# A change to a kernel

A Trainium2 kernel in Tile. Each change is traced through the code before it is run; then its result is given, and at the end why.

## The inputs

From the reference program:

~~~python
D_MODEL = 2048
BATCH = 1
SEQ = 512
DEPTH = 1
EPS = 1e-6
HEAD_DIM = 128
GLA_HEADS = 4
GLA_DK = 64
GLA_DV = 128
GLA_GATE_RANK = 16
GLA_TAU = 16.0
GLA_CHUNK = 64
DIL_HEADS = 12
DIL_PATTERNS = ((128, 1), (512, 4), (2048, 16))
ROPE_THETA = 500000.0
ROPE_DIM = HEAD_DIM // 4
MASK_VALUE = -1e30
PEER_HEADS = 8
PEER_NKEYS = 128
PEER_NEXPERTS = PEER_NKEYS * PEER_NKEYS
PEER_QDIM = 256
PEER_TOPK = 16
PEER_TOKEN_BLOCK = 128
GLA_QK_W = GLA_HEADS * GLA_DK
GLA_V_W = GLA_HEADS * GLA_DV
DIL_W = DIL_HEADS * HEAD_DIM
MIX_W = GLA_V_W + DIL_W
IN_SPLITS = (GLA_QK_W, GLA_QK_W, GLA_V_W, GLA_GATE_RANK, GLA_GATE_RANK, GLA_V_W, DIL_W, DIL_W, DIL_W)
IN_W = sum(IN_SPLITS)
kernel_name = 'hybrid_gla_dilated_peer_encoder'
_drawn_inputs = setup_inputs
def setup_inputs(seed: int = 0) -> dict:
    key = jax.random.key(seed)
    ks = jax.random.split(key, 16)
    f32 = jnp.float32
    def nrm(k, shape, scale):
        return jax.random.normal(k, shape, f32) * scale
    def gain(k, shape):
        return 1.0 + 0.02 * jax.random.normal(k, shape, f32)
    L = DEPTH
    return {
        'x': nrm(ks[0], (BATCH, SEQ, D_MODEL), 1.0),
        'norm1_g': gain(ks[1], (L, D_MODEL)),
        'w_in': nrm(ks[2], (L, D_MODEL, IN_W), D_MODEL ** -0.5),
        'gla_up_f': nrm(ks[3], (L, GLA_GATE_RANK, GLA_QK_W), GLA_GATE_RANK ** -0.5),
        'gla_bias_f': nrm(ks[4], (L, GLA_QK_W), 0.1),
        'gla_up_b': nrm(ks[5], (L, GLA_GATE_RANK, GLA_QK_W), GLA_GATE_RANK ** -0.5),
        'gla_bias_b': nrm(ks[6], (L, GLA_QK_W), 0.1),
        'gla_out_g': gain(ks[7], (L, GLA_V_W)),
        'q_norm_g': gain(ks[8], (L, HEAD_DIM)),
        'k_norm_g': gain(ks[9], (L, HEAD_DIM)),
        'w_out': nrm(ks[10], (L, MIX_W, D_MODEL), MIX_W ** -0.5),
        'norm2_g': gain(ks[11], (L, D_MODEL)),
        'peer_w_query': nrm(ks[12], (L, D_MODEL, PEER_HEADS * PEER_QDIM), D_MODEL ** -0.5),
        'peer_sub_keys': nrm(ks[13], (L, PEER_HEADS, 2, PEER_NKEYS, PEER_QDIM // 2), (PEER_QDIM // 2) ** -0.5),
        'peer_down': nrm(ks[14], (L, PEER_NEXPERTS, D_MODEL), D_MODEL ** -0.5),
        'peer_up': nrm(ks[15], (L, PEER_NEXPERTS, D_MODEL), PEER_HEADS ** -0.5),
    }
def setup_inputs(seed=0):
    import zlib
    import numpy as np
    out = dict(_drawn_inputs(seed))
    spreads = {}
    factors = {'gla_bias_f': 3.024,
     'gla_bias_b': 2.943,
     'gla_out_g': 12.24,
     'q_norm_g': 6.661,
     'k_norm_g': 5.796,
     'norm2_g': 10.897}
    for name, (base, spread) in spreads.items():
        noise = np.random.default_rng([zlib.crc32(name.encode()), seed]).standard_normal(out[name].shape)
        drawn = base * np.exp(spread * noise) if base else spread * noise
        out[name] = jnp.asarray(drawn.astype(out[name].dtype))
    for name, factor in factors.items():
        out[name] = (out[name] * factor).astype(out[name].dtype)
    return out
~~~

## The kernel

This version passes the check below. Parts that the changes do not touch are left out, as marked.

~~~python
from contextlib import ExitStack
import numpy as np
import concourse.bass as bass
import concourse.tile as tile
from concourse import mybir
from concourse._compat import with_exitstack
from concourse.masks import make_identity
F32 = mybir.dt.float32
F32R = mybir.dt.float32r
BF16 = mybir.dt.bfloat16
I32 = mybir.dt.int32
U32 = mybir.dt.uint32
AF = mybir.ActivationFunctionType
OP = mybir.AluOpType
AX = mybir.AxisListType
PSUM = bass.MemoryType.PSUM
DRAM = bass.MemoryType.DRAM
S = 512
D = 2048
NT = D // 128
NB = S // 128
DENSE = 384
DB = DENSE // 128
EPS = 1e-6
NK = 128
SLOTS = 128
LOW = -3.4e38
# ... lines 28 to 31 left out
        self.src, self.lo_engine = [], []
        self.loaded, self.split = [], []
        self.at = 0
    def add(self, src, lo_engine=None):
# ... lines 36 to 55 left out
    def next(self):
        n = self.at
        self.load(n + self.raw)
        self.halve(n + 1 + min(self.ahead, n))
        self.at += 1
        r = self.split[n]
        self.split[n] = None
        return r
@with_exitstack
def layer(ctx, tc, A, out_t, out_g):
    nc = tc.nc
    ctx.enter_context(tc.manual_schedule())
    def pool(stack, name, bufs=1, **kw):
        if kw.get("space") is not DRAM:
            kw["reuse_waits"] = "tile"
        return stack.enter_context(tc.tile_pool(name=name, bufs=bufs, **kw))
    def copy(out, in_, scale=None):
        if scale is None:
            nc.scalar.copy(out, in_)
        else:
            nc.scalar.activation(out, in_, AF.Copy, scale=scale)
    def split(hi, lo, src):
        nc.scalar.copy(hi, src)
        nc.vector.tensor_tensor(lo, src, hi.bitcast(F32), op=OP.subtract)
    def mm3(out, sh, sl, mh, ml, first, last):
        nc.tensor.matmul(out, sh, mh, start=first, stop=False)
        nc.tensor.matmul(out, sh, ml, start=False, stop=False)
        nc.tensor.matmul(out, sl, mh, start=False, stop=last)
# ... lines 84 to 91 stand in the diff
    ident = const.tile([128, 128], F32, name="ident")
    plan = {}
    clock = [0]
    def at(n, f, *a):
        assert n >= clock[0], (n, clock[0])
        plan.setdefault(n, []).append((f, a))
    def tick():
        for f, a in plan.pop(clock[0], []):
# ... lines 100 to 105 left out
    small = pool(front, "small", 3)
    nc.scalar.preload_act_table_set("natural_log_exp_and_others")
    def rsqrt(ss, n, scale, extra=1.0):
        var = small.tile([128, n], F32, name=f"rs_v{n}")
        nc.vector.tensor_scalar(var, ss, scale, EPS, op0=OP.mult, op1=OP.add)
        r = small.tile([128, n], F32, name=f"rs_r{n}")
        nc.scalar.activation(r, var, AF.Ln)
        nc.scalar.activation(r, r, AF.Exp, scale=-0.5)
        t = small.tile([128, n], F32, name=f"rs_t{n}")
        nc.vector.tensor_tensor(t, var, r, op=OP.mult)
        nc.vector.tensor_tensor(t, t, r, op=OP.mult)
        nc.vector.tensor_scalar(t, t, -0.5, 1.5, op0=OP.mult, op1=OP.add)
        o = small.tile([128, n], F32, name=f"rs_o{n}")
        if extra == 1.0:
            nc.vector.tensor_tensor(o, r, t, op=OP.mult)
        else:
            nc.vector.scalar_tensor_tensor(o, r, extra, t, op0=OP.mult, op1=OP.mult)
        return o
    ones = small.tile([128, 128], F32, name="ones", bufs=1)
    def broadcast(bank, r, nb, out):
        for t in range(nb):
            dg = small.tile([128, 128], F32, name="dg", bufs=2)
            nc.vector.tensor_scalar(dg, ident, r[:, t:t + 1], None, op0=OP.mult)
            nc.tensor.matmul(bank[:, t * 128:(t + 1) * 128], ones, dg, start=True, stop=True)
        copy(out, bank[:, :nb * 128])
    work = front.enter_context(ExitStack())
    wp = pool(work, "wp")
    ws = Stream(nc, wp, "w", 4, 3, 1)
# ... lines 134 to 145 left out
    def pj():
        return ps.tile([128, 512], F32, name="pj", tag="pj", bufs=5)
    def pa():
        return ps.tile([128, 512], F32, name="pa", tag="pa", bufs=3)
    out_stage = front.enter_context(ExitStack())
    with ExitStack() as st:
        s_x = st.enter_context(ExitStack())
        xp = pool(s_x, "xp")
        xh = xp.tile([128, NT, S], F32R, name="xh")
        xl = xp.tile([128, NT, S], F32R, name="xl")
        r1 = xp.tile([128, NB], F32, name="r1")
        rb = xp.tile([128, S], F32, name="rb")
        with ExitStack() as s2:
            ld = pool(s2, "ld", side="right")
# ... lines 160 to 166 stand in the diff
            nc.vector.memset(ones, 1.0)
            sq = ld.tile([128, S], F32, name="sq")
            def x_split(q):
                for a in range(2):
                    dt = 2 * q + a
# ... lines 172 to 188 stand in the diff
                wh, wl = ws.next()
                for a in range(2):
                    dt = 2 * q + a
# ... lines 192 to 200 stand in the diff
                wh, wl = ws.next()
                for a in range(2):
                    dt = 2 * q + a
                    for t in range(NB):
                        ts = slice(t * 128, t * 128 + 128)
                        mm3(o[t], xh[:, dt, ts], xl[:, dt, ts], wh[:, a, :], wl[:, a, :], dt == 0, dt == NT - 1)
                if q == 7:
                    done(o)
                tick()
        with ExitStack() as s2:
# ... lines 211 to 223 left out
            nc.gpsimd.dma_start(og, A["out_g"][0:1, :].to_broadcast([128, 512]))
            keep = gl.tile([128, S], F32, name="keep")
            nc.gpsimd.memset(keep, 1.0)
            nc.gpsimd.memset(keep.rearrange("p (n c) -> p n c", c=64)[:, :, 0:1], 0.0)
            sts = []
            for i in range(4):
                s_ = gl.tile([128, 128], F32, name=f"st{i}")
# ... lines 231 to 241 stand in the diff
            on = None
            G = {}
            def gate1(ct, d):
                rows = slice(32 * d, 32 * d + 16)
                bias = gb[:, d, ct:ct + 1]
                z = pa()
                nc.tensor.matmul(z, up[rows, ct * 128:(ct + 1) * 128], gd[rows, :], start=True, stop=True)
# ... lines 249 to 277 left out
            def gate3(ct, d):
                g = G[ct, d]
                qi, ki, rest = g["qi"], g["ki"], g["rest"]
                dec = gl.tile([128, 8], F32, name=f"dec{ct}{d}")
# ... lines 282 to 286 left out
            def gate4(ct, d):
# ... lines 288 to 291 left out
                kn = gl.tile([128, NB, 128], F32, name=f"kn{ct}{d}")
                copy(kn.rearrange("p t c -> p (t c)"), kt)
                g["kn"] = kn
            def states(ct, d):
                g = G[ct, d]
                sb = gl.tile([128, 8, 128], F32, name=f"sb{ct}{d}")
# ... lines 298 to 315 stand in the diff
                    t, h = divmod(u, 4)
                    ct, hp = divmod(h, 2)
                    ts = slice(t * 128, (t + 1) * 128)
                    cs = slice(hp * 64, hp * 64 + 64)
                    sc = pa()
                    for d in range(2):
                        nc.tensor.matmul(sc[:, d * 128:(d + 1) * 128], G[ct, d]["ki"][cs, ts], G[ct, d]["qi"][cs, ts],
# ... lines 323 to 325 left out
            def heads_out(units):
                nonlocal on
                if on is None:
                    on = gl.tile([128, NB, 4, 128], F32, name="on", tag="qk")
                for u in units:
                    t, h = divmod(u, 4)
                    ct, hp = divmod(h, 2)
                    cs = slice(hp * 64, hp * 64 + 64)
# ... lines 334 to 345 left out
                    jk = gl.tile([128, 128], F32, name="jk", bufs=2)
# ... lines 347 to 376 left out
            def done(o):
# ... lines 378 to 384 left out
        with ExitStack() as s2:
            ap = pool(s2, "at", side="right")
            cm = ap.tile([128, NB, S], BF16, name="cm")
            cb = ap.tile([128, NB, S], BF16, name="cb")
            rope = ap.tile([128, 2, NB, 16], F32, name="rope")
            gq = ap.tile([128, 2, 128], F32, name="gq")
            def constants():
                nc.gpsimd.dma_start(rope, A["rope"])
# ... lines 393 to 399 stand in the diff
            qn, tt, pt, prs, sms, ots = {}, {}, {}, {}, {}, {}
            def take(w):
                def f(o):
                    for t in range(NB):
                        n = ap.tile([128, 4, 128], F32, name="qn", bufs=4)
                        copy(n.rearrange("p h c -> p (h c)"), o[t], r1[:, t:t + 1])
                        qn[w, t] = n
                return f
            def normed(w, ts):
                for t in ts:
# ... lines 410 to 418 stand in the diff
                                                       op0=OP.mult, op1=OP.mult)
                    cs_ = rope[:, 0, t:t + 1, :].to_broadcast([128, 4, 16])
                    sn_ = rope[:, 1, t:t + 1, :].to_broadcast([128, 4, 16])
                    x1, x2 = n[:, :, 0:16], n[:, :, 16:32]
                    tm = small.tile([128, 4, 4, 16], F32, name="rt", bufs=2)
                    nc.gpsimd.tensor_tensor(tm[:, 0], x1, cs_, op=OP.mult)
# ... lines 425 to 429 left out
            def turned(w, ts):
# ... lines 431 to 438 left out
            def weigh(us):
                qt, kt = tt[0], tt[1]
                sc = {}
                for u in us:
                    h, t = divmod(u, NB)
                    sc[u] = pa()
# ... lines 445 to 452 stand in the diff
                    nc.scalar.activation(prs[u], prs[u], AF.Exp, bias=sms[u][:, 1:2])
                for u in us:
                    nc.vector.scalar_tensor_tensor(prs[u], prs[u], 1.0, cm[:, u % NB, :], op0=OP.mult, op1=OP.mult,
                                                   accum_out=sms[u][:, 2:3])
                for u in us:
                    nc.vector.reciprocal(sms[u][:, 3:4], sms[u][:, 2:3])
                    nc.vector.tensor_scalar(prs[u], prs[u], sms[u][:, 3:4], None, op0=OP.mult)
            def turn(us):
                for u in us:
# ... lines 462 to 468 stand in the diff
            def mix_load():
                for c in range(4):
                    mt[c] = ap.tile([128, S], F32, name="qn", bufs=4)
                    nc.gpsimd.dma_start(mt[c], mix_d[:, c, :])
            def mix_split(k):
# ... lines 474 to 476 left out
                else:
                    g, c = divmod(k, 2)
                    cs = slice(2 * c, 2 * c + 2)
                    split(mh[g][:, cs, :], ml[g][:, cs, :], mt[-g][:, cs, :])
            def out_granule(o, q):
                wh, wl = ws.next()
                for a in range(2):
                    k, kk = divmod(2 * q + a, 4)
                    f, l = q + a == 0, q == 7 and a == 1
                    for c in range(4):
                        cs = slice(c * 128, c * 128 + 128)
# ... lines 488 to 490 left out
            def mixed(g, us):
                vv = tt[2]
                for u in us:
# ... lines 494 to 505 left out
                    if t == NB - 1:
                        nc.scalar.dma_start(mix_d[:, 4 + 4 * g + h, :], ots[h])
            constants()
            take(0)(q0)
            for g in range(3):
# ... lines 511 to 527 stand in the diff
                else:
                    at(e + 5, mix_load)
                def done(o):
                    tt[2] = ap.tile([128, NB, 512], F32, name="vv")
                    for t in range(NB):
                        copy(tt[2][:, t, :], o[t], r1[:, t:t + 1])
                proj_n(done)
# ... lines 535 to 538 left out
            for q in range(4):
                mh.append(mp.tile([128, 4, S], F32R, name=f"mh{q}"))
                ml.append(mp.tile([128, 4, S], F32R, name=f"ml{q}"))
# ... lines 542 to 553 stand in the diff
                    mixed(2, range(6 + 3 * q, min(16, 9 + 3 * q)))
# ... lines 555 to 562 stand in the diff
    rg = gn.tile([128, 1], F32, name="rg")
    xhl = pool(ctx, "xhl", side="right")
    yh = xhl.tile([128, NT, DENSE], F32R, name="yh")
    yl = xhl.tile([128, NT, DENSE], F32R, name="yl")
    sg = small.tile([128, 4], F32, name="sg", bufs=1)
# ... lines 568 to 599 stand in the diff
        o = [pj() for _ in range(5)]
        for q in range(8):
            out_granule(o, q)
            if q < 4:
                scaled(4 * g - 4 + q)
        residual(g, o)
# ... lines 606 to 612 stand in the diff
    ga = slot.tile([128, SLOTS], F32, name="ga")
# ... lines 614 to 620 stand in the diff
        gh = qp.tile([128, NT, 128], F32R, name="gh")
        gl_ = qp.tile([128, NT, 128], F32R, name="gl")
        sk = qp.tile([128, 16, NK], F32, name="sk")
        nc.gpsimd.dma_start(sk, A["subk"])
        io = qp.tile([128, 16], F32, name="io")
# ... lines 626 to 635 stand in the diff
                nc.tensor.transpose(b[:, c * 128:(c + 1) * 128], xn[:, dt * 128:(dt + 1) * 128], ident)
            nc.scalar.copy(gh[:, 4 * q:4 * q + 4, :].rearrange("p a b -> p (a b)"), b)
            nc.vector.tensor_tensor(gl_[:, 4 * q:4 * q + 4, :].rearrange("p a b -> p (a b)"), b,
                                    gh[:, 4 * q:4 * q + 4, :].bitcast(F32).rearrange("p a b -> p (a b)"),
                                    op=OP.subtract)
        def rstd2():
            b = pa()
            for t in range(DB):
                nc.tensor.matmul(b[:, t:t + 1], sq[:, t * 128:(t + 1) * 128], ones[:, 0:1], start=True, stop=True)
            r = rsqrt(b[:, :DB], DB, 1.0 / D)
            broadcast(pa(), r, DB, rb2)
            s1 = small.tile([128, 1], F32, name="sg1")
            nc.vector.tensor_reduce(s1, sg, axis=AX.X, op=OP.add)
            nc.vector.tensor_copy(rg, rsqrt(s1, 1, 1.0 / D))
        class TopK:
            def __init__(self, t, g, sc):
# ... lines 652 to 686 stand in the diff
                nc.vector.tensor_scalar(sh[:, 0], bp, 4, None, op0=OP.logical_shift_right)
                nc.vector.tensor_scalar(sh[:, 1], bp, 2, None, op0=OP.logical_shift_right)
                pf = qp.tile([128, 2, 2, 16], F32, name="pf", bufs=2)
                a, b = pf[:, :, 0, :], pf[:, :, 1, :]
                nc.vector.scalar_tensor_tensor(a, sh[:, 1], 12.0, sh[:, 0], op0=OP.subtract, op1=OP.max)
                w = qp.tile([128, 2, 2, 16], F32, name="wk", bufs=2)
                nc.vector.scalar_tensor_tensor(w[:, 0], a, -16.0, bp, op0=OP.mult, op1=OP.add)
                nc.vector.scalar_tensor_tensor(w[:, 1], a, -4.0, bp, op0=OP.mult, op1=OP.add)
                nc.vector.scalar_tensor_tensor(b, w[:, 1], 48.0, w[:, 0], op0=OP.subtract, op1=OP.max)
                self.sm = small.tile([128, 6], F32, name="smk", bufs=4)
                for h in range(2):
                    k = (2 * self.g + h) * 16
                    ge, sm, bv = sel[self.t][:, 2, k:k + 16], self.sm, self.bv
                    nc.vector.tensor_scalar(sm[:, 3 * h:3 * h + 1], bv[:, h, 0:1], -1.0, None, op0=OP.mult)
                    nc.scalar.activation(ge, bv[:, h, :], AF.Exp, bias=sm[:, 3 * h:3 * h + 1],
                                         accum_out=sm[:, 3 * h + 1:3 * h + 2])
# ... lines 703 to 713 left out
            def finish(self):
                for h in range(2):
                    k = (2 * self.g + h) * 16
                    ge, sm = sel[self.t][:, 2, k:k + 16], self.sm
                    nc.vector.reciprocal(sm[:, 3 * h + 2:3 * h + 3], sm[:, 3 * h + 1:3 * h + 2])
                    nc.vector.tensor_scalar(ge, ge, sm[:, 3 * h + 2:3 * h + 3], None, op0=OP.mult)
        todo, late = [], []
        order = (0, 1, 2, 3)
        def pieces(n):
            for _ in range(min(n, len(todo))):
                todo.pop(0)()
        def queue(t, g, sc):
            k = TopK(t, g, sc)
            def last():
                k.decode()
# ... lines 729 to 736 stand in the diff
            copy(qg, o[4], rg)
            for c in range(4):
                nc.vector.tensor_tensor(qt[:, c, :DENSE], o[c][:, :DENSE], rb2, op=OP.mult)
            b = pa()
            for c in range(4):
                nc.tensor.transpose(b[:, c * 128:(c + 1) * 128], qg[:, c * 128:(c + 1) * 128], ident)
            copy(qt[:, :, DENSE:], b.rearrange("p (c t) -> p c t", t=128))
            for t in order:
# ... lines 745 to 748 left out
                sc = qp.tile([128, 4, NK], F32, name="sc", bufs=4)
# ... lines 750 to 753 left out
        for g in range(4):
            o = [pj() for _ in range(5)]
            held = None
            for q in range(8):
                w = ws.next()
                for a in range(2):
                    dt = 2 * q + a
                    for c in range(4):
                        cs = slice(c * 128, c * 128 + 128)
# ... lines 763 to 766 left out
                if g == 0:
# ... lines 768 to 770 left out
                        query_g(held, 2 * q - 2, o)
                        query_g(held, 2 * q - 1, o)
# ... lines 773 to 779 stand in the diff
            assert not todo
            scores_of(g, o)
        upv = A["up"].rearrange("(i j) d -> j i d", j=128)
        for sb in range(NK // E):
            for e in range(sb * E, sb * E + E):
                for q in range(2):
                    ws.add(A["downT"][e, :, 8 * q:8 * q + 8, :], nc.gpsimd if e < 3 else None)
# ... lines 787 to 794 left out
        pre, banks = [], []
        def pre_act(new_bank):
            b = new_bank()[:, :DENSE]
            act_half(b, 0)
            act_half(b, 1)
            banks.append(b)
        def pre_store():
# ... lines 802 to 816 stand in the diff
        for t in range(DB):
            b = pa()
            for c in range(3):
                nc.tensor.transpose(b[:, c * 128:(c + 1) * 128], sel[t][:, c, :], ident)
            copy(it[:, :, t * 128:(t + 1) * 128], b[:, :384].rearrange("p (c t) -> p c t", t=128))
    with ExitStack() as st:
# ... lines 823 to 829 stand in the diff
            for q in range(16):
                t0 = tg * 64 + q * 4
                eq = gp.tile([128, 2, 4, 128], F32, name="eq", bufs=3)
                nc.vector.tensor_tensor(eq, it[:, 0:2, t0:t0 + 4].unsqueeze(3).to_broadcast([128, 2, 4, 128]), io4,
                                        op=OP.is_equal)
                nc.gpsimd.tensor_tensor(eq[:, 0], eq[:, 0], it[:, 2, t0:t0 + 4].unsqueeze(2).to_broadcast([128, 4, 128]),
                                        op=OP.mult)
                b = pj().rearrange("p (t i) -> p t i", i=128)
                for u in range(4):
# ... lines 839 to 853 stand in the diff
    def fetch_rows(step):
        if step < 2 * SLOTS:
            k = step % SLOTS
            fetched[step] = t = rows.tile([128, D], F32, name="row", bufs=3)
            nc.gpsimd.indirect_dma_start(out=t, out_offset=None, in_=A["down"] if step < SLOTS else A["up"],
                                         in_offset=bass.IndirectOffsetOnAxis(ap=idx[:, k:k + 1], axis=0))
    def gather(step):
# ... lines 861 to 863 left out
        if step < SLOTS:
            nc.vector.tensor_tensor_reduce(t, t, xn, 1.0, 0.0, OP.mult, OP.add, ga[:, k:k + 1])
            if k == SLOTS - 1:
                nc.scalar.activation(ga, ga, AF.Gelu_apprx_tanh, scale=rg)
                nc.vector.tensor_tensor(ga, ga, gate, op=OP.mult)
        elif k == 0:
            nc.vector.tensor_scalar(xn, t, ga[:, 0:1], None, op0=OP.mult)
        else:
# ... lines 872 to 880 stand in the diff
        def step(self):
# ... lines 882 to 901 stand in the diff
        while pipe and pipe[0].done == 3:
            pipe.pop(0)
        steps[0] += 1
        while gathered[0] < min(2 * SLOTS, steps[0] * 2 * SLOTS // total):
            gather(gathered[0])
# ... lines 907 to 929 stand in the diff
                hi, lo = ws.next()
                for b in range(2):
                    w = av[2 * q + b]
                    for c in range(4):
                        cs = slice(c * 128, (c + 1) * 128)
                        mm3(o[c], hi[:, b, cs], lo[:, b, cs], w.hi, w.lo, q + b == 0, q == 3 and b == 1)
                if q == 3:
                    for c in range(4):
                        dt = 4 * dc + c
                        nc.vector.tensor_tensor(x1[:, dt, :], x1[:, dt, :], o[c], op=OP.add)
                        if sb == NK // E - 1:
                            nc.sync.dma_start(out_t[:, dt, :], x1[:, dt, :])
# ... lines 942 to 948 stand in the diff
    c = np.ascontiguousarray
    x = i["x"][0]
    w = i["w_in"][0]
    cols = [w[:, 0:512], w[:, 512:1024], w[:, 1056:1568]]
    for g in range(3):
        for b in (1568, 3104, 4640):
            cols.append(w[:, b + 512 * g:b + 512 * g + 512])
# ... lines 956 to 968 left out
    same = (p[:, None] // 64) == (p[None, :] // 64)
    tri = np.stack([same & (p[:, None] <= p[None, :]), same & (p[:, None] > p[None, :])], 1).astype(np.int32)
    a = {
        "xT": c(tiles(x.T)),
# ... lines 973 to 1001 left out
    A = {k[3:-5]: nc.dram_tensor(k, v.shape, mybir.dt.from_np(v.dtype), kind="ExternalInput").ap()
         for k, v in arrays.items()}
# ... lines 1004 to 1010 left out
~~~

## The check

Each version is built for the chip and then run in the instruction-level simulator with its race detector on. The run must end, and the outputs must be finite and agree with the reference within bounds. A version can fail by a data race, a semaphore race, a deadlock, NaN or inf, wrong values, a read of memory that it has not written, or a refusal by the build. The simulator fills memory that was never written with NaN and refuses most reads of bytes that still belong to an earlier tile. Tile gives a tile its slot at its first write; tiles of one tag take their slots in the order in which the code first writes them, while other ready work may be reordered; a deadlock over slots is found when the kernel is built.

## Change 1, to the kernel above

~~~diff
--- before.py
+++ after.py
@@ -84,8 +84,9 @@
     const = pool(ctx, "const")
     dram = pool(ctx, "dram", 1, space=DRAM)
     mix_d = dram.tile([128, NT, S], F32, name="mix_d")
-    x1_d = dram.tile([128, D], F32, name="x1_d")
-    gt_d = dram.tile([NK, 128, DENSE], F32, name="gt_d")
+    x1_d = dram.tile([128, NT, DENSE], F32, name="x1_d")
+    x1g_d = dram.tile([128, D], F32, name="x1g_d")
+    gt_d = dram.tile([DENSE // 64, NK // 2, 128, 128], F32, name="gt_d")
     g1 = const.tile([128, NT], F32, name="g1")
     nc.gpsimd.dma_start(g1, A["g1"])
     g2 = const.tile([128, NT], F32, name="g2")
@@ -160,7 +161,9 @@
             xt = []
             for q in range(8):
                 t = ld.tile([128, 2, S], F32, name=f"xt{q}")
-                nc.sync.dma_start(t, A["xT"][:, 2 * q:2 * q + 2, :])
+                for a in range(0, 2, 1 if q == 0 else 2):
+                    w = 1 if q == 0 else 2
+                    nc.sync.dma_start(t[:, a:a + w, :], A["xT"][:, 2 * q + a:2 * q + a + w, :])
                 xt.append(t)
                 ws.load(min(q + 1, 4))
             make_identity(nc, ident)
@@ -172,17 +175,13 @@
                     copy(xh[:, dt, :], xt[q][:, a, :], g1[:, dt:dt + 1])
                     nc.vector.scalar_tensor_tensor(xl[:, dt, :], xt[q][:, a, :], g1[:, dt:dt + 1],
                                                    xh[:, dt, :].bitcast(F32), op0=OP.mult, op1=OP.subtract)
+            def x_square(q):
+                for a in range(2):
+                    dt = 2 * q + a
                     t = sq if dt == 0 else ld.tile([128, S], F32, name="sqt", bufs=3)
                     nc.scalar.square(t, xt[q][:, a, :])
                     if dt:
                         nc.gpsimd.tensor_tensor(sq, sq, t, op=OP.add)
-            def rstd1():
-                b = pa()
-                for t in range(NB):
-                    nc.tensor.matmul(b[:, t:t + 1], sq[:, t * 128:(t + 1) * 128], ones[:, 0:1],
-                                     start=True, stop=True)
-                nc.vector.tensor_copy(r1, rsqrt(b[:, :NB], NB, 1.0 / D))
-                broadcast(pa(), r1, NB, rb)
             o0 = [pj() for _ in range(4)]
             for q in range(8):
                 x_split(q)
@@ -192,9 +191,20 @@
                     for c in range(4):
                         cs = slice(c * 128, c * 128 + 128)
                         mm3(o0[c], wh[:, a, cs], wl[:, a, cs], xh[:, dt, :], xl[:, dt, :], dt == 0, dt == NT - 1)
-                if q == 7:
-                    rstd1()
+                x_square(q)
                 tick()
+            o_gd = pj()
+            wh, wl = ws.next()
+            for dt in range(NT):
+                mm3(o_gd[:48, :], wh[:, dt, :], wl[:, dt, :], xh[:, dt, :], xl[:, dt, :], dt == 0, dt == NT - 1)
+                if dt == 3:
+                    b = pa()
+                    for t in range(NB):
+                        nc.tensor.matmul(b[:, t:t + 1], sq[:, t * 128:(t + 1) * 128], ones[:, 0:1],
+                                         start=True, stop=True)
+                    nc.vector.tensor_copy(r1, rsqrt(b[:, :NB], NB, 1.0 / D))
+                if dt == 11:
+                    broadcast(pa(), r1, NB, rb)
         def proj_n(done):
             o = [pj() for _ in range(NB)]
             for q in range(8):
@@ -231,11 +241,7 @@
                 nc.gpsimd.memset(s_, 0.0)
                 sts.append(s_)
             gd = gl.tile([48, S], F32, name="gd")
-            o = pj()
-            wh, wl = ws.next()
-            for dt in range(NT):
-                mm3(o[:48, :], wh[:, dt, :], wl[:, dt, :], xh[:, dt, :], xl[:, dt, :], dt == 0, dt == NT - 1)
-            nc.vector.tensor_tensor(gd, o[:48, :], rb[:48, :], op=OP.mult)
+            nc.vector.tensor_tensor(gd, o_gd[:48, :], rb[:48, :], op=OP.mult)
             tick()
             va = gl.tile([128, NB, 512], F32, name="va")
             gr = gl.tile([128, NB, 512], F32, name="gr")
@@ -298,18 +304,18 @@
                 g["sb"] = sb
                 order = list(range(8)) if d == 0 else list(range(7, -1, -1))
                 nc.gpsimd.memset(sb[:, order[0], :], 0.0)
-                for j in range(7):
-                    n, nx = order[j], order[j + 1]
-                    if j % 4 == 0:
-                        inc = pa()
+                inc = [pa(), pa()]
+                for n in order[:7]:
                     hs = slice((n % 2) * 64, (n % 2) * 64 + 64)
-                    io = slice((j % 4) * 128, (j % 4) * 128 + 128)
+                    ns = slice(n // 2 * 128, n // 2 * 128 + 128)
                     for hp in range(2):
                         cs = slice(hp * 64, hp * 64 + 64)
                         h = 2 * ct + hp
-                        nc.tensor.matmul(inc[cs, io], g["kn"][hs, n // 2, cs],
+                        nc.tensor.matmul(inc[n % 2][cs, ns], g["kn"][hs, n // 2, cs],
                                          va[hs, n // 2, h * 128:(h + 1) * 128], start=True, stop=True)
-                    nc.vector.scalar_tensor_tensor(sb[:, nx, :], sb[:, n, :], g["dec"][:, n:n + 1], inc[:, io],
+                for n, nx in zip(order, order[1:]):
+                    nc.vector.scalar_tensor_tensor(sb[:, nx, :], sb[:, n, :], g["dec"][:, n:n + 1],
+                                                   inc[n % 2][:, n // 2 * 128:n // 2 * 128 + 128],
                                                    op0=OP.mult, op1=OP.add)
             def scores(units):
                 for u in units:
@@ -393,7 +399,7 @@
                 nc.gpsimd.dma_start(gq[:, 0, :], A["q_g"][0:1, :].to_broadcast([128, 128]))
                 nc.gpsimd.dma_start(gq[:, 1, :], A["k_g"][0:1, :].to_broadcast([128, 128]))
                 for t in range(NB):
-                    c_ = ap.tile([128, S], F32, name="pr", bufs=6)
+                    c_ = ap.tile([128, S], F32, name="pr", bufs=8)
                     nc.gpsimd.dma_start(c_, A["cmul"][:, t, :])
                     nc.vector.tensor_copy(cm[:, t, :], c_)
                     nc.vector.tensor_scalar(cb[:, t, :], c_, 0.0, -1e30, op0=OP.is_equal, op1=OP.mult)
@@ -410,9 +416,8 @@
                     n = qn[w, t]
                     ss = small.tile([128, 4], F32, name="ss4")
                     for h in range(4):
-                        jk = ap.tile([128, 128], F32, name="jka", bufs=2)
-                        nc.vector.scalar_tensor_tensor(jk, n[:, h, :], 1.0, n[:, h, :], op0=OP.mult,
-                                                       op1=OP.mult, accum_out=ss[:, h:h + 1])
+                        jk = ap.tile([128, 128], F32, name="jka", bufs=1)
+                        nc.scalar.activation(jk, n[:, h, :], AF.Square, accum_out=ss[:, h:h + 1])
                     r = rsqrt(ss, 4, 1.0 / 128, 128 ** -0.5 if w == 0 else 1.0)
                     for h in range(4):
                         nc.vector.scalar_tensor_tensor(n[:, h, :], n[:, h, :], r[:, h:h + 1], gq[:, w, :],
@@ -445,8 +450,8 @@
                     nc.tensor.matmul(sc[u], qt[:, h, t * 128:(t + 1) * 128], kt[:, h, :], start=True, stop=True)
                 for u in us:
                     t = u % NB
-                    prs[u] = ap.tile([128, S], F32, name="pr", bufs=6)
-                    sms[u] = small.tile([128, 4], F32, name="sm", bufs=8)
+                    prs[u] = ap.tile([128, S], F32, name="pr", bufs=8)
+                    sms[u] = small.tile([128, 4], F32, name="sm", bufs=9)
                     nc.vector.tensor_tensor_reduce(prs[u], sc[u], cb[:, t, :], 1.0, LOW, OP.add, OP.max,
                                                    sms[u][:, 0:1])
                     nc.vector.tensor_scalar(sms[u][:, 1:2], sms[u][:, 0:1], -1.0, None, op0=OP.mult)
@@ -462,7 +467,7 @@
                     tp = pa()
                     for kb in range(NB):
                         nc.tensor.transpose(tp[:, kb * 128:(kb + 1) * 128], prs[u][:, kb * 128:(kb + 1) * 128], ident)
-                    pt[u] = ap.tile([128, NB, 128], F32, name="pt", bufs=17)
+                    pt[u] = ap.tile([128, NB, 128], F32, name="pt", bufs=16)
                     copy(pt[u].rearrange("p k t -> p (k t)"), tp)
                     del prs[u], sms[u]
             mh, ml, mt = [], [], {}
@@ -511,17 +516,17 @@
                 e = clock[0] - 1
                 for t in range(NB):
                     at(e + 1 + t, normed, 0, (t,))
-                    at(e + 2 + t, turned, 0, (t,))
+                    at(e + 3 + t, turned, 0, (t,))
                 proj_n(take(1))
                 e += 8
                 at(e + 1, normed, 1, (0, 1))
-                at(e + 2, turned, 1, (0, 1))
                 at(e + 2, normed, 1, (2, 3))
-                at(e + 3, turned, 1, (2, 3))
-                us = [tuple(range(3 * k, 16 if k == 4 else 3 * k + 3)) for k in range(5)]
-                for k in range(5):
-                    at(e + 5 + k, turn, us[k])
-                    at(e + 4 + k, weigh, us[k])
+                at(e + 3, turned, 1, (0, 1))
+                at(e + 4, turned, 1, (2, 3))
+                us = [tuple(range(4 * k, 4 * k + 4)) for k in range(4)]
+                for k in range(4):
+                    at(e + 6 + k, turn, us[k])
+                    at(e + 5 + k, weigh, us[k])
                 if g < 2:
                     for k in range(8):
                         at(e + 9 + k, mixed, g, (2 * k, 2 * k + 1))
@@ -542,12 +547,12 @@
             for g in (1, 2):
                 mt[-g] = ap.tile([128, 4, S], F32, name=f"qt{g - 1}")
                 nc.gpsimd.dma_start(mt[-g], mix_d[:, 4 * g:4 * g + 4, :])
-            turn(us[4])
             plan.clear()
             mixed(2, (0, 1, 2))
             mix_split(0)
             mixed(2, (3, 4, 5))
             mix_split(1)
+            turn(us[3])
             o = [pj() for _ in range(5)]
             for q in range(8):
                 if q < 4:
@@ -555,8 +560,6 @@
                 out_granule(o, q)
                 if q < 4:
                     mix_split(2 + q)
-    xres = pool(ctx, "xres", side="right")
-    x1 = xres.tile([128, NT, DENSE], F32, name="x1")
     gn = pool(ctx, "gn", side="right")
     xn = gn.tile([128, D], F32, name="xn")
     rb2 = gn.tile([128, DENSE], F32, name="rb2")
@@ -568,32 +571,36 @@
     sq = small.tile([128, DENSE], F32, name="sq2", bufs=1)
     nc.gpsimd.dma_start(g2, A["g2"])
     tp2 = pool(out_stage, "tp2")
-    xt, xg = {}, {}
+    xt, xg, x1 = {}, {}, {}
     def fetch(g):
+        gs = slice(g * 512, (g + 1) * 512)
         xt[g] = tp2.tile([128, 4, DENSE], F32, name="xt2")
         nc.gpsimd.dma_start(xt[g], A["xT"][:, 4 * g:4 * g + 4, :DENSE])
-        xg[g] = tp2.tile([128, 512], F32, name="xg")
-        nc.gpsimd.dma_start(xg[g], A["xg"][:, g * 512:(g + 1) * 512])
+        xg[g] = tp2.tile([128, 512], F32, name="xg"), tp2.tile([128, 512], F32, name="g2b")
+        nc.gpsimd.dma_start(xg[g][0], A["xg"][:, gs])
+        nc.gpsimd.dma_start(xg[g][1], A["g2r"][0:1, gs].to_broadcast([128, 512]))
     def residual(g, o):
+        gs = slice(g * 512, (g + 1) * 512)
+        x1[g] = tp2.tile([128, 4, DENSE], F32, name="x1")
         for c in range(4):
-            dt = 4 * g + c
-            nc.vector.tensor_tensor(x1[:, dt, :], o[c][:, :DENSE], xt[g][:, c, :], op=OP.add)
-        gs = slice(g * 512, (g + 1) * 512)
-        nc.vector.tensor_tensor(xn[:, gs], o[4], xg[g], op=OP.add)
-        jk = tp2.tile([128, 512], F32, name="jk2")
-        nc.scalar.activation(jk, xn[:, gs], AF.Square, accum_out=sg[:, g:g + 1])
+            nc.vector.tensor_tensor(x1[g][:, c, :], o[c][:, :DENSE], xt[g][:, c, :], op=OP.add)
+        xr = tp2.tile([128, 512], F32, name="xr")
+        nc.vector.tensor_tensor(xr, o[4], xg[g][0], op=OP.add)
+        nc.scalar.activation(o[4], xr, AF.Square, accum_out=sg[:, g:g + 1])
+        nc.vector.tensor_tensor(xn[:, gs], xr, xg[g][1], op=OP.mult)
+        nc.scalar.dma_start(x1g_d[:, gs], xr)
+        nc.scalar.dma_start(x1_d[:, 4 * g:4 * g + 4, :], x1[g])
         if g < 3:
             fetch(g + 1)
     def scaled(dt):
-        nc.scalar.activation(yh[:, dt, :], x1[:, dt, :], AF.Copy, scale=g2[:, dt:dt + 1])
-        nc.vector.scalar_tensor_tensor(yl[:, dt, :], x1[:, dt, :], g2[:, dt:dt + 1], yh[:, dt, :].bitcast(F32),
+        x = x1[dt // 4][:, dt % 4, :]
+        nc.scalar.activation(yh[:, dt, :], x, AF.Copy, scale=g2[:, dt:dt + 1])
+        q = sq if dt == 0 else tp2.tile([128, DENSE], F32, name="q2", bufs=2)
+        nc.scalar.square(q, x)
+        nc.vector.scalar_tensor_tensor(yl[:, dt, :], x, g2[:, dt:dt + 1], yh[:, dt, :].bitcast(F32),
                                        op0=OP.mult, op1=OP.subtract)
-        q = sq
         if dt:
-            q = tp2.tile([128, DENSE], F32, name="q2", bufs=2)
-        nc.gpsimd.tensor_tensor(q, x1[:, dt, :], x1[:, dt, :], op=OP.mult)
-        if dt:
-            nc.gpsimd.tensor_tensor(sq, sq, q, op=OP.add)
+            nc.vector.tensor_tensor(sq, sq, q, op=OP.add)
     fetch(0)
     residual(0, o)
     for g in range(1, 4):
@@ -606,7 +613,6 @@
     for c in range(4):
         scaled(12 + c)
     out_stage.close()
-    nc.scalar.dma_start(x1_d, xn)
     slot = pool(ctx, "slot", side="right")
     idx = slot.tile([128, SLOTS], I32, name="idx")
     gate = slot.tile([128, SLOTS], F32, name="gate")
@@ -614,7 +620,7 @@
     slot2 = ctx.enter_context(ExitStack())
     it = pool(slot2, "slot2", side="right").tile([128, 3, DENSE], F32, name="it")
     E = 8
-    PRE = 6
+    PRE = E
     prep = pool(work, "prep")
     with ExitStack() as st:
         qp = pool(st, "qp")
@@ -626,10 +632,6 @@
         nc.gpsimd.dma_start(io, A["iota"][:, 0:16])
         sel = [qp.tile([128, 3, SLOTS], F32, name=f"sel{t}") for t in range(NB)]
         def turned_x(q):
-            gs = slice(q * 512, q * 512 + 512)
-            g2b = qp.tile([128, 512], F32, name="g2b", tag="sc", bufs=4)
-            nc.gpsimd.dma_start(g2b, A["g2r"][0:1, gs].to_broadcast([128, 512]))
-            nc.vector.tensor_tensor(xn[:, gs], xn[:, gs], g2b, op=OP.mult)
             b = pa()
             for c in range(4):
                 dt = 4 * q + c
@@ -652,35 +654,44 @@
                 self.t, self.g, self.sc = t, g, sc
                 self.tv = qp.tile([128, 4, 16], F32, name="tv", bufs=2)
                 self.ti = qp.tile([128, 4, 16], U32, name="ti", bufs=2)
-            def side(self, m):
-                src, tv, ti = self.sc[:, m, :], self.tv, self.ti
-                rp = qp.tile([128, NK], F32, name="rp", bufs=2)
-                nc.vector.max(tv[:, m, 0:8], src)
-                nc.vector.max_index(ti[:, m, 0:8], tv[:, m, 0:8], src)
-                nc.vector.match_replace(rp, tv[:, m, 0:8], src, LOW)
-                nc.vector.max(tv[:, m, 8:16], rp)
-                nc.vector.max_index(ti[:, m, 8:16], tv[:, m, 8:16], rp)
-            def pairs(self, h):
-                if h == 0:
-                    self.tf = qp.tile([128, 4, 16], F32, name="tf", bufs=2)
-                    nc.gpsimd.tensor_copy(self.tf, self.ti)
-                    self.bv = qp.tile([128, 2, 16], F32, name="bv", bufs=2)
-                    self.bp = qp.tile([128, 2, 16], U32, name="bp", bufs=2)
-                    self.cd = qp.tile([128, 2, 112], F32, name="cd", bufs=2)
-                    tv = self.tv.rearrange("p (h c) k -> p h c k", c=2)
-                    for a0, a1, nb, at_ in ((0, 4, 16, 0), (4, 16, 4, 64)):
-                        na = a1 - a0
-                        nc.vector.tensor_tensor(
-                            self.cd[:, :, at_:at_ + na * nb].rearrange("p h (a b) -> p h a b", b=nb),
-                            tv[:, :, 0, a0:a1].unsqueeze(3).to_broadcast([128, 2, na, nb]),
-                            tv[:, :, 1, 0:nb].unsqueeze(2).to_broadcast([128, 2, na, nb]), op=OP.add)
-                bv, bp, cf = self.bv, self.bp, self.cd[:, h, :]
-                rp = qp.tile([128, 112], F32, name="rp2", bufs=2)
-                nc.vector.max(bv[:, h, 0:8], cf)
-                nc.vector.max_index(bp[:, h, 0:8], bv[:, h, 0:8], cf)
-                nc.vector.match_replace(rp, bv[:, h, 0:8], cf, LOW)
-                nc.vector.max(bv[:, h, 8:16], rp)
-                nc.vector.max_index(bp[:, h, 8:16], bv[:, h, 8:16], rp)
+            def side(self, ms):
+                tv, ti = self.tv, self.ti
+                src = {m: self.sc[:, m, :] for m in ms}
+                rp = {m: qp.tile([128, NK], F32, name="rp", bufs=4) for m in ms}
+                for m in ms:
+                    nc.vector.max(tv[:, m, 0:8], src[m])
+                for m in ms:
+                    nc.vector.match_replace(rp[m], tv[:, m, 0:8], src[m], LOW)
+                for m in ms:
+                    nc.vector.max_index(ti[:, m, 0:8], tv[:, m, 0:8], src[m])
+                for m in ms:
+                    nc.vector.max(tv[:, m, 8:16], rp[m])
+                for m in ms:
+                    nc.vector.max_index(ti[:, m, 8:16], tv[:, m, 8:16], rp[m])
+            def pairs(self):
+                self.tf = qp.tile([128, 4, 16], F32, name="tf", bufs=2)
+                nc.gpsimd.tensor_copy(self.tf, self.ti)
+                self.bv = bv = qp.tile([128, 2, 16], F32, name="bv", bufs=2)
+                self.bp = bp = qp.tile([128, 2, 16], U32, name="bp", bufs=2)
+                cd = qp.tile([128, 2, 112], F32, name="cd", bufs=2)
+                tv = self.tv.rearrange("p (h c) k -> p h c k", c=2)
+                for a0, a1, nb, at_ in ((0, 4, 16, 0), (4, 16, 4, 64)):
+                    na = a1 - a0
+                    nc.vector.tensor_tensor(
+                        cd[:, :, at_:at_ + na * nb].rearrange("p h (a b) -> p h a b", b=nb),
+                        tv[:, :, 0, a0:a1].unsqueeze(3).to_broadcast([128, 2, na, nb]),
+                        tv[:, :, 1, 0:nb].unsqueeze(2).to_broadcast([128, 2, na, nb]), op=OP.add)
+                rp = qp.tile([128, 2, 112], F32, name="rp2", bufs=2)
+                for h in range(2):
+                    nc.vector.max(bv[:, h, 0:8], cd[:, h, :])
+                for h in range(2):
+                    nc.vector.match_replace(rp[:, h, :], bv[:, h, 0:8], cd[:, h, :], LOW)
+                for h in range(2):
+                    nc.vector.max_index(bp[:, h, 0:8], bv[:, h, 0:8], cd[:, h, :])
+                for h in range(2):
+                    nc.vector.max(bv[:, h, 8:16], rp[:, h, :])
+                for h in range(2):
+                    nc.vector.max_index(bp[:, h, 8:16], bv[:, h, 8:16], rp[:, h, :])
             def decode(self):
                 bp = self.bp.bitcast(I32)
                 sh = qp.tile([128, 2, 2, 16], I32, name="sh", bufs=2)
@@ -729,8 +740,7 @@
                 if late:
                     late.pop().finish()
                 late.append(k)
-            todo.extend([lambda: k.side(0), lambda: k.side(1), lambda: k.side(2), lambda: k.side(3),
-                         lambda: k.pairs(0), lambda: k.pairs(1), last])
+            todo.extend([lambda: k.side((0, 1)), lambda: k.side((2, 3)), k.pairs, last])
         def scores_of(g, o):
             qt = qp.tile([128, 4, S], F32, name="qT")
             qg = qp.tile([128, 512], F32, name="qg")
@@ -773,7 +783,7 @@
                     if q == 2:
                         rstd2()
                     held = w
-                pieces(4 if q % 2 else 3)
+                pieces(2)
             if held:
                 query_g(held, NT - 2, o)
                 query_g(held, NT - 1, o)
@@ -802,15 +812,15 @@
             t = prep.tile([128, DENSE], F32, name=f"pre{len(pre)}")
             nc.vector.tensor_tensor(t, banks.pop(0), rb2, op=OP.mult)
             pre.append(t)
-        pieces(4)
-        for k in range(3):
+        pieces(2)
+        for k in range(4):
             pre_act(pj)
-            pieces(8)
+            pieces(4)
             if k:
                 pre_store()
         assert not todo
         late.pop().finish()
-        t = qp.tile([128, SLOTS], F32, name="fi", tag="rp", bufs=2)
+        t = qp.tile([128, SLOTS], F32, name="fi", tag="rp", bufs=4)
         nc.vector.scalar_tensor_tensor(t, sel[3][:, 0, :], 128.0, sel[3][:, 1, :], op0=OP.mult, op1=OP.add)
         nc.vector.tensor_copy(idx, t)
         nc.vector.tensor_copy(gate, sel[3][:, 2, :])
@@ -823,7 +833,6 @@
         gp = pool(st, "gp")
         io = gp.tile([128, 128], F32, name="io128")
         nc.gpsimd.dma_start(io, A["iota"])
-        gtv = gt_d.rearrange("i j t -> j i t")
         io4 = io.unsqueeze(1).unsqueeze(1).to_broadcast([128, 2, 4, 128])
         for tg in range(DENSE // 64):
             gs = [gp.tile([128, 64, 64], F32, name="gs", bufs=3) for _ in range(2)]
@@ -839,15 +848,22 @@
                     nc.tensor.matmul(b[:, u, :], eq[:, 1, u, :], eq[:, 0, u, :], start=True, stop=True)
                 for c in range(2):
                     copy(gs[c][:, :, q * 4:q * 4 + 4], b[:, :, 64 * c:64 * c + 64].rearrange("p t i -> p i t"))
-                if q == 8 and tg in (1, 3, 5):
+                if q == 8 and tg in (1, 3):
                     pre_act(pa)
                 if q == 4 and banks:
                     pre_store()
             for c in range(2):
-                nc.scalar.dma_start(gtv[:, 64 * c:64 * c + 64, tg * 64:(tg + 1) * 64], gs[c])
-        pre_store()
-        assert len(pre) == PRE and not banks
+                nc.scalar.dma_start(gt_d[tg, 32 * c:32 * c + 32].rearrange("a j x -> j a x"),
+                                    gs[c].rearrange("p (a i) t -> p a (i t)", i=2))
+        for k in range(2):
+            pre_act(pa)
+        while banks:
+            pre_store()
+        assert len(pre) == PRE
     slot2.close()
+    xres = pool(ctx, "xres", side="right")
+    x1 = xres.tile([128, NT, DENSE], F32, name="x1")
+    nc.scalar.dma_start(x1, x1_d)
     rows = pool(ctx, "rows", side="right")
     d2 = pool(work, "d2")
     fetched = {}
@@ -872,9 +888,9 @@
             nc.vector.scalar_tensor_tensor(xn, t, ga[:, k:k + 1], xn, op0=OP.mult, op1=OP.add)
     gates = {}
     def fetch_gates(e):
-        if e < NK:
-            gates[e] = d2.tile([128, DENSE], F32, name="g", bufs=4)
-            nc.sync.dma_start(gates[e], gt_d[e])
+        if e < NK and e % 2 == 0:
+            gates[e] = d2.tile([128, DENSE // 64, 2, 64], F32, name="g", bufs=3)
+            nc.sync.dma_start(gates[e].rearrange("p g i t -> p g (i t)"), gt_d[:, e // 2].rearrange("g j x -> j g x"))
     class Weighted:
         def __init__(self, e, a=None, bank=None):
             self.e, self.a, self.bank, self.done = e, a, bank, 0
@@ -882,20 +898,21 @@
             self.done += 1
             if self.done == 1:
                 if self.a is None:
-                    self.a = d2.tile([128, DENSE], F32, name="a", bufs=3)
+                    self.a = prep.tile([128, DENSE], F32, name=f"pre{self.e % E}")
                     nc.vector.tensor_tensor(self.a, self.bank, rb2, op=OP.mult)
                 nc.scalar.activation(self.a, self.a, AF.Gelu_apprx_tanh)
             elif self.done == 2:
-                nc.vector.tensor_tensor(self.a, self.a, gates.pop(self.e), op=OP.mult)
+                v = self.a.rearrange("p (g t) -> p g t", t=64)
+                nc.vector.tensor_tensor(v, v, gates[self.e & -2][:, :, self.e % 2, :], op=OP.mult)
                 self.hi = d2.tile([128, DENSE], F32R, name="ah", bufs=E + 2)
                 nc.scalar.copy(self.hi, self.a)
-                fetch_gates(self.e + 4)
+                fetch_gates(self.e + 5)
             else:
                 self.lo = d2.tile([128, DENSE], F32R, name="al", bufs=E + 2)
                 nc.vector.tensor_tensor(self.lo, self.a, self.hi.bitcast(F32), op=OP.subtract)
     pipe = []
     steps, gathered = [0], [0]
-    total = 32 * (NK // E) - 2 * PRE - 12
+    total = 32 * (NK // E) - 2 * PRE - 8
     def after():
         for w in pipe:
             w.step()
@@ -907,23 +924,27 @@
             gathered[0] += 1
     fetch_rows(0)
     fetch_rows(1)
-    for e in range(4):
+    for e in range(0, 6, 2):
         fetch_gates(e)
     for sb in range(NK // E):
         av = []
         for e in range(E):
-            if sb == 0 and e < PRE:
+            if sb == 0:
                 av.append(Weighted(e, pre[e]))
                 continue
             bank = pa()[:, :DENSE]
             for q in range(2):
                 act_half(bank, q)
-                if sb == 0 and e < PRE + 2:
-                    k = 2 * (e - PRE) + q
-                    pipe.extend(av[2 * k:min(2 * k + 2, PRE)])
                 after()
             av.append(Weighted(sb * E + e, bank=bank))
             pipe.append(av[-1])
+        if sb == 0:
+            for e in range(E):
+                pipe.append(av[e])
+                for w in pipe:
+                    w.step()
+                while pipe and pipe[0].done == 3:
+                    pipe.pop(0)
         for dc in range(4):
             o = [pj()[:, :DENSE] for _ in range(4)]
             for q in range(4):
@@ -942,7 +963,7 @@
                 after()
     assert gathered[0] == 2 * SLOTS and not pipe
     t = rows.tile([128, D], F32, name="row", bufs=3)
-    nc.gpsimd.dma_start(t, x1_d)
+    nc.gpsimd.dma_start(t, x1g_d)
     nc.vector.tensor_tensor(xn, xn, t, op=OP.add)
     nc.sync.dma_start(out_g, xn)
 def _lay_out(i):
~~~

### Trace

1. Hunks in order.
- DRAM: `x1_d` becomes [128,16,384], `x1g_d` [128,2048] is new, `gt_d` becomes [6,64,128,128].
- `xt0` loads in two DMAs.
- `x_square` split off; `rstd1` inlined into the `o_gd` loop (fifth `pj`, two `pa`).
- `gd` reads `o_gd`.
- `states`: two `pa` banks by parity of `n`.
- Tag `pr` 6→8, `sm` 8→9, `pt` 17→16; `jka` on ScalarE, bufs 1.
- Attention plan: four groups of four units; `turn(us[3])` moved after `mix_split(1)`.
- `x1` per group in `tp2`; new `xr`, `g2b`; Square writes PSUM `o[4]`; stores to `x1_d`, `x1g_d`.
- `PRE = 8`; `turned_x` loses its scaling.
- `TopK` regrouped, four pieces a unit; `rp` bufs 4; `pieces` counts changed.
- `pre_act`/`pre_store` counts; new `gt_d` store; `xres` reloaded from `x1_d`.
- Gates fetched in pairs, tag `g` bufs 3; `a` reuses `pre{e % E}`; `total`; sb 0 pipeline; final read of `x1g_d`.

2. Front. For q=0 the loop gives a=0,1 with w=1; otherwise a=0 with w=2, so all of `xt` is loaded. `o0` holds four `pj` slots and `o_gd` takes the fifth. `sq` is complete after `x_square(7)`, before the matmuls at dt==3. Those matmuls go to `pa` banks, so their `start=True` leaves the `o_gd` group alone. `rb` is written at dt==11, before `gd` reads it. The `ws.next()` keeps its place in stream order unless lines 211-223 (left out) call one.

3. `states`. For d=0, n=0..6: even n write `inc[0]` columns 0,128,256,384 on row tile 0; odd n write `inc[1]` columns 0,128,256 on row tile 64. For d=1, n=7..1 mirrors this. Each row tile has its own bank; the Trainium skill, PSUM — Partial Sum Buffer, does not let different row tiles access one bank at the same time. `zip(order, order[1:])` reads the same seven n. Each matmul has start and stop set, so nothing accumulates.

4. Attention clock. `tick` pops `clock[0]`; `proj_n` ticks eight times. After `proj_n(take(1))` and `e += 8`, the third projection ticks e+1..e+8. `weigh` runs at e+5..e+8, `turn` at e+6..e+9. In each k, `turn` at e+6+k is appended before `weigh(us[k+1])` at the same tick. `turned(1,(2,3))` at e+4 precedes `weigh(us[0])` at e+5. For g<2, `turn(us[3])` is appended at e+9 before `mixed(g,(0,1))`. For g=2 tick e+9 is cleared and `turn(us[3])` is called directly. `mixed(2, range(6+3q, ...))` covers 6-8, 9-11, 12-14, 15, all after it. Data order holds.

5. Four `pa()` in `weigh` on three banks: is it a deadlock? The fourth matmul needs the bank of `sc[u0]`, freed by the `tensor_tensor_reduce` of u0, which needs the first matmul, a `pr` slot and an `sm` slot. The old last group, `range(12, 16)`, had four units as well. `pr` holds at most eight, `sm` at most eight of nine. No cycle here.

6. Tag `pt` at 16. `mixed(g,(2k,2k+1))` runs at e+9+k; next group's e' = e+24, so its `turn(us[0])` at e+30 comes after the last `mixed` at e+16. At e+9, `turn(us[3])` brings the count to exactly 16 before any `mixed`. That fits. For g=2, twelve are made, six consumed, four added.

7. g=2 and `mix_load` at e+5 on tag `qn`: the `normed`/`turned` events at e+1..e+4 free all four slots first. `mt[-g]` reuses `qt0`/`qt1`, last read by `weigh(us[3])` at e+8.

8. Residual. `x1` in `tp2` has one slot. `residual(g)` writes `x1[g]` after `scaled(4g-4..4g-1)` have read `x1[g-1]` in the q<4 trips, and after the store of `x1[g-1]` was issued; the framework waits on both. `nc.scalar.activation(o[4], xr, AF.Square, ...)` writes fp32 to PSUM, a 4-byte dtype and legal for ScalarE; it follows the DVE read of `o[4]` through `xr`. The next user of that bank begins with start set. `xn` now holds `xr * g2`, the value `turned_x` formed before, while `sg` and `x1g_d` take unscaled `xr`. `fetch(g+1)` follows every read of `xt2`, `xg`, `g2b`.

9. Space. `xres` (24 KiB) leaves the out stage; `tp2` gains x1 6 KiB, xr 2, g2b 2, loses jk2 2. Pool `at`: `pr` +4 KiB, `pt` −2 KiB, `jka` −0.5 KiB, net +1.5 KiB. `prep` +3 KiB. Late phase: `g` 9 KiB against 6, `a` −4.5. The totals cannot be formed from the printed lines.

10. `TopK` counts. Four units a group give 16 pieces; 8 × `pieces(2)` = 16, so `assert not todo` holds. After the last group: 2 + 4×4 = 18 ≥ 16. `side` takes two of four `rp` slots. Each first `max_index` still reads the unreplaced source with its own `max` values, and each second one reads `rp`.

11. `pre` banks. The first loop makes four `pj` banks and stores three; one remains. tg0 q4 stores it (4). tg1 q8 acts, tg2 q4 stores (5); tg3 q8 acts, tg4 q4 stores (6). Two more acts on `pa` and two stores make 8 = PRE. During the gate loop the held `pj` bank leaves four slots for `b`. Expert order stays 0..7 in stream order.

12. `gt_d` layout. `gs[c][j, i', t]` has i = 64c+i'. With i' = 2a+ii the store puts it at `gt_d[tg, 32c+a, j, ii*64+t]`, and i//2 = 32c+a. The fetch reads `gt_d[:, e//2]` as j, g, x into [128,6,2,64], and `[:, :, e % 2, :]` picks ii. Token = g·64+t matches `v`. All six tg and both c are written.

13. Tag `g`, three slots. Fetched first: 0,2,4. Step 2 of e=1 fetches 6 after its multiply, the last reader of `gates[0]`. e=3 fetches 8, and so on; e=121 fetches 126, e=123 asks 128 and is refused by `e < NK`. Every even pair is present before use.

14. sb 0 pipeline. After trip e=7, `av[7]` has done 1 and `av[6]` done 2. `w.lo` of `av[6]`, `av[7]` is read at q=3. The `after()` in the dc loop sits at the q level by its indent; after q=0 and q=1 both reach 3, and `av[5]` is done by trip 7. For later sb, `av[7]` is appended last and reaches 3 after q=0,1,2, in time for q=3. `pre{e%8}` is rewritten for e+8 only after step 3 of e has read it.

15. `total`: old 512−12−12 = 488, new 512−16−8 = 488. `after()` calls: sb 0 has 16, others 32, so 16+15×32 = 496 ≥ 488; the final assert holds. The reloaded `x1` is written by DMA from `x1_d`, whose four slices were stored in `residual`, before its first add.

16. Weighing. No printed line yields a fault. The riskiest new accesses are the reuse of `prep` names and slot `pt` at exactly 16, closed by step order in `Weighted.step` and by `turn` preceding `mixed` within 16 tiles. An SBUF refusal remains possible but unshown. The forecast is a pass.

Verdict before the run: it passes the check (chance of passing: 66 in 100).

### Result

The version passed the check.

## Why change 1 passed

A near version failed with a data race:

~~~text
PsumBankConflict: PSUM bank conflict (core 0): PE WRITE(pa_975) and the earlier PE WRITE(pa_975) both use PSUM bank 7, partitions 0-31, and nothing orders them: the earlier instruction is PE instruction #485 and engine PE is only synchronized with PE instructions through #453. PSUM collision: two Tensor Engine matmuls from different row tiles (stationary operands at SBUF partitions 0 and 64, tiling mode 64x64) write the same PSUM bank quadrant (partitions 0-63 and 0-63) without ordering. The PE array runs different row tiles of one tiling mode concurrently; on trn2 this is NRT error 1004 (PSUM_COLLISION) at 4 or more fp32 columns per matmul and silently wrong sums at 1-2 columns.
[cut]
~~~

From that version to this one:

~~~diff
--- before.py
+++ after.py
@@ -305,20 +305,17 @@
                 order = list(range(8)) if d == 0 else list(range(7, -1, -1))
                 nc.gpsimd.memset(sb[:, order[0], :], 0.0)
-                for j0 in (0, 4):
-                    js = range(j0, min(7, j0 + 4))
-                    inc = pa()
-                    for j in js:
-                        n = order[j]
-                        hs = slice((n % 2) * 64, (n % 2) * 64 + 64)
-                        for hp in range(2):
-                            cs = slice(hp * 64, hp * 64 + 64)
-                            h = 2 * ct + hp
-                            nc.tensor.matmul(inc[cs, (j - j0) * 128:(j - j0) * 128 + 128], g["kn"][hs, n // 2, cs],
-                                             va[hs, n // 2, h * 128:(h + 1) * 128], start=True, stop=True)
-                    for j in js:
-                        n, nx = order[j], order[j + 1]
-                        nc.vector.scalar_tensor_tensor(sb[:, nx, :], sb[:, n, :], g["dec"][:, n:n + 1],
-                                                       inc[:, (j - j0) * 128:(j - j0) * 128 + 128],
-                                                       op0=OP.mult, op1=OP.add)
+                inc = [pa(), pa()]
+                for n in order[:7]:
+                    hs = slice((n % 2) * 64, (n % 2) * 64 + 64)
+                    ns = slice(n // 2 * 128, n // 2 * 128 + 128)
+                    for hp in range(2):
+                        cs = slice(hp * 64, hp * 64 + 64)
+                        h = 2 * ct + hp
+                        nc.tensor.matmul(inc[n % 2][cs, ns], g["kn"][hs, n // 2, cs],
+                                         va[hs, n // 2, h * 128:(h + 1) * 128], start=True, stop=True)
+                for n, nx in zip(order, order[1:]):
+                    nc.vector.scalar_tensor_tensor(sb[:, nx, :], sb[:, n, :], g["dec"][:, n:n + 1],
+                                                   inc[n % 2][:, n // 2 * 128:n // 2 * 128 + 128],
+                                                   op0=OP.mult, op1=OP.add)
             def scores(units):
                 for u in units:
~~~

The weakest place is `states`. The change issues all fourteen matmuls before any VectorE read, and their stationary operand `g["kn"][hs, n // 2, cs]` starts at partition 0 for even `n` and 64 for odd `n`: two row tiles. The deciding rule comes from the message and agrees with the Trainium skill, PSUM — Partial Sum Buffer: matmuls from different row tiles of one tiling mode must not write one bank quadrant without synchronisation.

`inc = [pa(), pa()]` with `inc[n % 2]` keeps the rule. The bank and `hs` follow the same parity, so each bank sees one row tile. The two `hp` writes go to disjoint partitions as column tiles, which that page allows.

The near version used one `inc = pa()` for up to four consecutive `j`, with the reads in a later loop. Its message (stationary operands at partitions 0 and 64, mode 64x64, outputs 0-63 twice, `pa_975`) likely names the `hp` = 0 matmuls of two steps of opposite parity.

The original kernel also shared a bank. There the `scalar_tensor_tensor` reading `inc[:, io]` stood between steps, and Tile likely made the next matmul wait for that read. A run on the chip: not run.

The trace in hindsight. Step 3 decided it: "Each row tile has its own bank". Step 16 named `prep` and `pt` as the riskiest accesses, whereas the near version failed in `states`.

Several steps rested on left-out lines. Step 2 did so for the order of `ws.next()`. Steps 4 and 6 did so for the clock increment in `tick`, the projection behind "e' = e+24" and what `mixed` frees. Step 7 did so for the names `qt0`/`qt1`, and step 8 for the start flag in `out_granule`.

The pass settles the SBUF space left open in steps 9 and 16, and the stream order in step 2.

To carry over. When matmuls are hoisted away from the VectorE reads that stood between them, list each matmul's stationary start partition and tiling mode against its PSUM bank, and check that no bank quadrant is written from two row tiles of one tiling mode without a wait or an explicit drain.
